# A change to a kernel

A Trainium2 kernel in Tile. Each change is traced through the code before it is run; then its result is given, and at the end why.

## The inputs

From the reference program:

~~~python
D_MODEL = 1024
BATCH = 1
SEQ = 512
DEPTH = 1
CHUNK = 64
CONV_CH = D_MODEL
CONV_WIDTH = 31
SG_WIDTH = D_MODEL
SG_HEADS = 8
SG_HEAD_DIM = SG_WIDTH // SG_HEADS
SG_BLOCK = 128
N_GROUPS = 4
EXPERTS_PER_GROUP = 8
N_EXPERTS = N_GROUPS * EXPERTS_PER_GROUP
TOP_K = 2
D_EXPERT = D_MODEL // 2
EXPERT_BLOCK = 256
IN_COLS = 2 * CONV_CH + 2 * SG_WIDTH + 2 * D_MODEL
EPS = 1e-6
N_HEADS_A = 8
HEAD_DIM_A = 64
N_IDX_HEADS = 16
IDX_DIM = 64
TOPK_MAX = 256
N_HEADS_B = 8
QK_NOPE_DIM = 64
QK_ROPE_DIM = 32
V_DIM_B = 64
Q_LORA = 384
KV_LORA = 256
D_MIX = N_HEADS_A * HEAD_DIM_A + N_HEADS_B * V_DIM_B
D_FF = 2816
ROPE_THETA = 10000.0
Q_BLOCK = 128
PROJ_SIZES = (
    N_HEADS_A * HEAD_DIM_A,
    HEAD_DIM_A,
    HEAD_DIM_A,
    N_IDX_HEADS * IDX_DIM,
    IDX_DIM,
    N_IDX_HEADS,
    Q_LORA,
    KV_LORA,
    QK_ROPE_DIM,
)
D_PROJ = sum(PROJ_SIZES)
_drawn_inputs = setup_inputs
def setup_inputs(seed=0):
    out = dict(first_inputs(seed))
    for name, value in second_inputs(seed + 1).items():
        if name != "x":
            out[name + "_2"] = value
    return out
def setup_inputs(seed=0):
    import zlib
    import numpy as np
    out = dict(_drawn_inputs(seed))
    spreads = {}
    factors = {'conv_ln_g': 2.897,
     'sg_ln_g': 3.708,
     'sg_ln_b': 3.307,
     'b_sg': 4.55,
     'b_router_group': 3.818,
     'b_router_expert': 4.312,
     'g_q_lat_2': 5.801,
     'g_kv_lat_2': 3.269,
     'g_ffn2_2': 3.158}
    for name, (base, spread) in spreads.items():
        noise = np.random.default_rng([zlib.crc32(name.encode()), seed]).standard_normal(out[name].shape)
        drawn = base * np.exp(spread * noise) if base else spread * noise
        out[name] = __import__('jax').numpy.asarray(drawn.astype(out[name].dtype))
    for name, factor in factors.items():
        out[name] = (out[name] * factor).astype(out[name].dtype)
    return out
~~~

## The kernel

This version passes the check below. Parts that the changes do not touch are left out, as marked.

~~~python
import math
from contextlib import ExitStack
import concourse.bass as bass
import concourse.tile as tile
from concourse import mybir
F32 = mybir.dt.float32
F32R = mybir.dt.float32r
I32 = mybir.dt.int32
AF = mybir.ActivationFunctionType
ALU = mybir.AluOpType
AX = mybir.AxisListType.X
DRAM = bass.MemoryType.DRAM
PSUM = bass.MemoryType.PSUM
T, D = 512, 1024
NT = T // 128
ND = D // 128
NE, NG, EG, DE = 32, 4, 8, 512
FF = 2816
NF = FF // 128
CW = 31
EPS = 1e-6
BIG = 1.0e30
TAKEN = -3.0e38
TOPK = 128
CONV_LATER = 2000
FFN_FIRST = 2
# ... lines 27 to 35 stand in the diff
SPLITS = 2
def sequence():
    small = list(range(NBIG, NE))
    seq = list(range(NFIXED))
    for b in range(NFIXED, NBIG):
        seq += [small.pop(0), small.pop(0), b]
    return seq + small
SEQ = sequence()
RAW = 2
SP_LAG = 4
EARLY = 100
# ... lines 47 to 53 stand in the diff
        ("g_kv_lat_2", 2), ("conv_w", 8 * CW)]
VOFF, _o = {}, 0
for _n, _w in VECS:
    VOFF[_n] = _o
    _o += _w
NV = _o
C_ID, C_U, C_IE, C_ID32, C_ID4, C_TOK, C_ONE, C_IDX, NC_ = 0, 128, 256, 288, 320, 324, 328, 456, 457
class Blocks:
# ... lines 62 to 66 left out
class Stream:
    def __init__(self, net, items, loads, ahead):
        self.net, self.items, self.loads, self.ahead = net, items, loads, ahead
        self.raw, self.q, self.nl, self.ns, self.at = {}, [], 0, 0, 0
    def load(self, n):
        while self.nl < min(n, len(self.items)):
            key, fetch, _ = self.items[self.nl]
# ... lines 74 to 78 left out
    def split(self, n):
        while self.ns < min(n, len(self.items)):
            self.load(self.ns + 1)
            key, _, view = self.items[self.ns]
            self.q.append(self.net.wtile(view(self.raw[key])))
            self.ns += 1
    def __next__(self):
        self.at += 1
        self.load(self.at + self.loads)
        self.split(self.at + self.ahead)
        return self.q.pop(0)
class Net:
    def __init__(self, tc, ctx, A, out):
        self.tc, self.nc, self.A, self.out, self.ctx = tc, tc.nc, A, out, ctx
        nc = self.nc
        ec = ctx.enter_context
        self.own = None
# ... lines 96 to 99 left out
        self.wp = ec(tc.tile_pool(name="wp", bufs=3))
# ... lines 101 to 104 left out
        self.x = c.tile([128, ND, T], F32, name="x")
        self.vec = c.tile([128, NV], F32, name="vec")
        nc.scalar.dma_start(self.vec, A["vec"])
        self.cc = c.tile([128, NC_], F32, name="cc")
        nc.scalar.dma_start(self.cc, A["cc"])
        self.ident = self.cc[:, C_ID:C_ID + 128]
        self.ones = c.tile([128, 128], F32, name="ones")
        nc.vector.memset(self.ones, 1.0)
        self.table = self.dr.tile([ROUNDS * 128 * NE, 4], I32, name="table")
        self.ordd = self.dr.tile([1, NE], I32, name="ordd")
        self.hrow = self.dr.tile([T, D], F32, name="hrow")
        self.yrow = self.dr.tile([2 * T, D], F32, name="yrow")
        self.pay = c.tile([128, NT, 2, 4], I32, name="pay")
# ... lines 118 to 123 stand in the diff
    def load_x(self):
        for k in range(ND):
            self.nc.sync.dma_start(self.x[:, k, :], self.A["x"][:, k, :])
    def v(self, name, k):
        o = VOFF[name] + k
        return self.vec[:, o:o + 1]
    def t8(self, shape, dt=F32):
        if self.own is not None:
            return self.take("t8", shape, dt)
        return self.p8.tile(shape, dt, name="t8", tag="t8")
    def t4(self, shape, dt=F32):
        if self.own is not None:
            return self.take("t4", shape, dt)
        return self.p4.tile(shape, dt, name="t4", tag="t4")
    def t2(self, n=512, dt=F32):
        if self.own is not None:
            return self.take("t2", [128, n], dt)
        return self.p2.tile([128, n], dt, name="t2", tag="t2")
    def take(self, tag, shape, dt):
        t = self.own[tag].pop(0)
        if len(shape) == 3:
            t = t.rearrange("p (a b) -> p a b", b=shape[2])
        return t
    def s(self, name, shape, dt=F32, bufs=None):
        return self.sm.tile(shape, dt, name=name, tag=name, bufs=bufs)
    def keep(self, name, shape, dt=F32):
        return self.ph.tile(shape, dt, name=name, tag=name, bufs=1)
# ... lines 151 to 156 stand in the diff
    def hilo(self, hi, lo, src):
        nc = self.nc
        nc.scalar.copy(hi, src)
        nc.vector.tensor_tensor(lo, src, hi.bitcast(F32), op=ALU.subtract)
    def half(self, hi, lo, src, g):
        a = self.nc.scalar.mul(hi, src, g)
        b = self.nc.vector.scalar_tensor_tensor(lo, src, g, hi.bitcast(F32), op0=ALU.mult, op1=ALU.subtract)
        return a, b
    def square(self, acc, src, first, scale=1.0):
        t = acc if first else self.t2()
# ... lines 167 to 169 left out
    def wtile(self, view):
        shape = list(view.shape)
        if self.own is not None:
            wh, wl = (w.rearrange("p a b -> p (a b)").rearrange("p (a b) -> p a b", b=shape[2])
                      for w in self.own["w"].pop(0))
            self.hilo(wh, wl, view)
            return wh, wl
        wh = self.wp.tile(shape, F32R, name="wh", tag="wh")
        wl = self.wp.tile(shape, F32R, name="wl", tag="wl")
        self.hilo(wh, wl, view)
        return wh, wl
    def stream(self, items, loads=4, ahead=2):
        return Stream(self, items, loads, ahead)
    def load8(self, src):
        def f():
            r = self.t8(list(src.shape))
# ... lines 186 to 188 left out
    def load4(self, src):
        def f():
            r = self.t4(list(src.shape))
# ... lines 192 to 197 left out
    def mm3(self, acc, a, b, first, last):
        mm = self.nc.tensor.matmul
        mm(acc, a[1], b[0], start=first, stop=False)
        mm(acc, a[0], b[1], start=False, stop=False)
        mm(acc, a[0], b[0], start=False, stop=last)
    def rsqrt(self, v, n, nm):
# ... lines 204 to 206 left out
        t = self.s("rt", [128, 8])[:, :n]
        r = self.s(nm, [128, n])
# ... lines 209 to 215 left out
    def colsum(self, *sqs):
        p = self.ps()
        for n, sq in enumerate(sqs):
            for i in range(NT):
                self.nc.tensor.matmul(p[:, 2 * i:2 * i + 2], sq[:, i * 128:i * 128 + 128],
                                      self.ones[:, 0:2], start=n == 0 and i == 0, stop=n == len(sqs) - 1,
                                      skip_group_check=True)
        return p[:, 0:8].rearrange("p (a b) -> p a b", b=2)[:, :, 0]
    def rows(self, r):
        p = self.ps()
        for i in range(NT):
            self.nc.tensor.matmul(p[:, i * 128:i * 128 + 128],
                                  r[:, i:i + 1].to_broadcast([128, 128]), self.ident,
                                  start=True, stop=True)
        return p
    def bcast(self, r, nm):
        o = self.keep(nm, [128, 512])
        self.nc.scalar.copy(o, self.rows(r))
        return o
    def sumsq(self, blocks, n, scale=lambda k: 1.0):
        nc = self.nc
        acc = self.t2()
# ... lines 238 to 240 left out
    def rstd(self, accs, n, nm):
# ... lines 242 to 244 left out
        return self.rsqrt(v, NT, nm)
# ... lines 246 to 251 left out
    def rms(self):
        return self.rstd([self.sumsq(lambda k: self.x[:, k, :], ND)], D, "rtok")
    def mixer(self):
        nc, A = self.nc, self.A
        mul, add, sub = ALU.mult, ALU.add, ALU.subtract
# ... lines 257 to 263 left out
        for nm in ("w_sg_out", "w_conv_out", "w_out"):
            items += self.stat_items(nm, A[nm], range(8))
        st = self.stream(items)
        st.split(2)
        self.load_x()
        st.load(4)
        g = lambda k: self.v("norm_mix_g", k)
        sq = self.t2()
        rh, rl = self.blocks(ND, F32R), self.blocks(ND, F32R)
        ws = [st.q.pop(0) for _ in range(2)]
        raw = [self.ps() for _ in range(2 * RAW)]
        for k in range(ND):
# ... lines 276 to 278 left out
            for (wh, wl), acc in zip(ws, raw):
                self.mm3(acc, (wh[:, k], wl[:, k]), (rh[k], rl[k]), k == 0, k == ND - 1)
        st.at += 2
        with self.tc.high_priority(offset=EARLY):
            rbc = self.bcast(self.rstd([sq], D, "rtok"), "rbc")
        for acc in raw[2:]:
            wh, wl = next(st)
            for k in range(ND):
                self.mm3(acc, (wh[:, k], wl[:, k]), (rh[k], rl[k]), k == 0, k == ND - 1)
        xh, xl = self.blocks(ND, F32R), self.blocks(ND, F32R)
        for k in range(ND):
            t = self.t2()
            nc.vector.scalar_tensor_tensor(t, self.x[:, k, :], g(k), rbc, op0=mul, op1=mul)
            self.hilo(xh[k], xl[k], t)
        def proj():
            if raw:
                t = self.t2()
                nc.vector.tensor_tensor(t, raw.pop(0), rbc, op=mul)
                return t
            wh, wl = next(st)
            acc = self.ps()
            for k in range(ND):
                self.mm3(acc, (wh[:, k], wl[:, k]), (xh[k], xl[k]), k == 0, k == ND - 1)
            return acc
        y = self.blocks(ND)
        sm = self.keep("ysum", [128, 512])
        for c in range(ND):
# ... lines 306 to 308 left out
            if c % 3 == 0:
                gps = self.t8([128, 3, 544])
                nc.gpsimd.memset(gps[:, :, 0:32], 0.0)
            gp = gps[:, c % 3, :]
            t2 = self.t2()
            nc.scalar.activation(t2, a2, AF.Sigmoid, bias=self.v("b_in", 8 + c))
            nc.vector.scalar_tensor_tensor(gp[:, 32:544], a1, self.v("b_in", c), t2, op0=add, op1=mul)
# ... lines 316 to 327 left out
        brow = self.t8([128, 2, 1024])
        nc.gpsimd.dma_start(brow[:, 0, :], A["b_v"].partition_broadcast(128))
        nc.gpsimd.dma_start(brow[:, 1, :], A["b_sg"].partition_broadcast(128))
        wsg = self.t8([128, 8, 128])
        nc.gpsimd.dma_start(wsg, A["w_sg"])
        nc.gpsimd.memset(wsg[64:128, :, 0:64], 0.0)
        v2 = [self.t8([128, 2, 1024]) for _ in range(2)]
        V = [v2[i // 2][:, i % 2, :] for i in range(NT)]
        for c in range(4):
            accs = [self.ps() for _ in range(NT)]
            for h in range(2):
                wh, wl = next(st)
                for i in range(NT):
                    tk = slice(i * 128, i * 128 + 128)
                    for k in range(4):
                        kk = 4 * h + k
                        self.mm3(accs[i][:, 0:256], (xh[kk][:, tk], xl[kk][:, tk]), (wh[:, k], wl[:, k]),
                                 kk == 0, kk == ND - 1)
            for i in range(NT):
                cs = slice(c * 256, c * 256 + 256)
                nc.vector.tensor_tensor(V[i][:, cs], accs[i][:, 0:256], brow[:, 0, cs], op=add)
                nc.scalar.activation(V[i][:, cs], V[i][:, cs], AF.Gelu)
        with self.tc.high_priority(offset=-VLN_LATER):
            self.value_norm(V)
            sgb = self.t4([128, 8, 128])
            for j in range(2):
                p = self.ps()
                nc.tensor.matmul(p, self.ones, wsg[:, 4 * j:4 * j + 4, :].rearrange("p h q -> p (h q)"),
# ... lines 356 to 362 left out
        def spatial(h):
            p = self.ps()
            for n in range(NT):
                nc.tensor.matmul(p[:, n * 128:n * 128 + 128], V[n][:, h * 128:h * 128 + 128],
                                 wsg[:, h, :], start=True, stop=True)
            t = self.t2()
            b = sgb[:, h:h + 1, :]
            nc.vector.scalar_tensor_tensor(t.rearrange("p (n q) -> p n q", q=128),
                                           p.rearrange("p (n q) -> p n q", q=128), self.v("sg_ln_g", h),
                                           b.to_broadcast([128, NT, 128]), op0=mul, op1=add)
# ... lines 373 to 385 left out
        def proj2(rh, rl):
            wh, wl = next(st)
            acc = self.ps()
            for k in range(ND):
                self.mm3(acc, (wh[:, k], wl[:, k]), (rh[k], rl[k]), k == 0, k == ND - 1)
            return acc
        mean = rt = acc = None
        for m in range(ND):
            pacc = proj2(sh, sl)
            nc.vector.scalar_tensor_tensor(gb[m], pacc, self.v("b_sg_out", m), gb[m], op0=add, op1=mul)
            if m == LN_AT[0]:
                mean = self.ps()
                nc.tensor.matmul(mean, self.ones, sm, start=True, stop=True)
                for k in range(ND):
                    nc.vector.scalar_tensor_tensor(y[k], mean, -1.0 / D, y[k], op0=mul, op1=add)
                acc = self.sumsq(lambda k: y[k], ND)
            if m == LN_AT[1]:
                rt = self.rstd([acc], D, "rconv")
            if m == LN_AT[2]:
                rc = self.bcast(rt, "rbc")
# ... lines 406 to 429 left out
    def value_norm(self, V):
        nc = self.nc
        mv = self.keep("mv", [128, NT, 2])
        for i in range(NT):
            stt = self.s("bn", [128, 2, 6])
            for h in range(2):
                nc.vector.bn_stats(stt[:, h, :], V[i][:, h * 512:h * 512 + 512])
# ... lines 437 to 442 left out
        for i in range(NT):
            nc.scalar.activation(V[i], V[i], AF.Identity, bias=mr[:, i:i + 1], scale=r[:, i:i + 1])
    def slots(self):
        nc = self.nc
        ini = self.t2(512, I32)
        ini4 = ini.rearrange("p (a c) -> p a c", c=4)
        nc.gpsimd.memset(ini4[:, :, 0:2], OOB)
        nc.gpsimd.memset(ini4[:, :, 2:4], 0)
        for o in range(0, ROUNDS, 4):
            n = min(4, ROUNDS - o)
            nc.gpsimd.dma_start(self.table[o * 128 * NE:(o + n) * 128 * NE, :].rearrange("(p a) c -> p (a c)", p=128),
                                ini[:, 0:n * 128])
        tok = self.cc[:, C_TOK:C_TOK + NT].rearrange("p (i o) -> p i o", o=1)
# ... lines 456 to 463 stand in the diff
            self.nc.gpsimd.memset(self.zero, 0.0)
        self.tc.keep_in_program_order(self.nc.sync.dma_start(self.yrow[j * 128:j * 128 + 128, :], self.zero))
    def router(self):
        nc, W = self.nc, NG + NE
        x4 = self.t8([128, 2, D])
        nc.gpsimd.memset(x4, 0.0)
        self.xts = [x4[:, b, :] for b in range(2)]
        nc.gpsimd.dma_start(self.br, self.A["b_router"].partition_broadcast(128))
        wr = self.t2(ND * W).rearrange("p (k w) -> p k w", k=ND)
# ... lines 473 to 476 left out
        self.hsq = acc = self.t2()
        self.rows_x = rows = [self.t4([128, D]) for _ in range(NT)]
        def step(k):
            self.square(acc, self.x[:, k, :], k == 0)
            for i in range(NT):
                nc.tensor.matmul(lg[:, i * W:i * W + W], self.x[:, k, i * 128:i * 128 + 128], wr[:, k, :],
                                 start=k == 0 and i == 0, stop=k == ND - 1, skip_group_check=True)
            t = self.t2()
# ... lines 485 to 491 left out
    def weights(self, e, ws):
        items = []
        gv, uv, dv = ws
        for kq in range(4):
            for nm, src in (("g", gv), ("u", uv)):
                items.append(((nm, e, kq // 2), self.load8(src[kq // 2]),
# ... lines 498 to 501 left out
    def moe_weights(self, e):
        if isinstance(e, int):
            return [w[e] for w in self.W3]
        return [w[bass.ds(e, 1)].rearrange("o h p k f -> (o h) p k f") for w in self.W3]
    def moe_stream(self):
        A = self.A
        self.W3 = (A["w_gate"], A["w_up"], A["w_down"])
# ... lines 509 to 517 stand in the diff
        for p in SEQ + [None]:
            if p is not None and p < NBIG:
                views += [(("gu"[j], p, kq // 2), slice(2 * (kq % 2), 2 * (kq % 2) + 2))
                          for kq in range(4) for j in range(2)]
            if last is not None and last < NBIG:
                views += [(("d", last, k // 2), slice(k % 2, k % 2 + 1)) for k in range(4)]
            last = p
        self.wviews, self.wat, self.wsplit, self.wnext = views, 0, 0, 0
        self.mload(MOE_MORE[0])
    def mload(self, n):
        while self.wat < min(n, len(self.wkeys)):
            nm, p, h = self.wkeys[self.wat]
            if p not in self.wreg:
                e = p
                if p >= NFIXED:
                    e = self.nc.sync.value_load(self.order[0:1, p:p + 1], min_val=0, max_val=NE - 1)
                self.wreg[p] = self.moe_weights(e)
            self.wraw[nm, p, h] = self.load8(self.wreg[p]["gud".index(nm)][h])()
            self.wat += 1
    def raw_next(self, key):
        self.mload(self.windex[key] + MOE_WINDOW)
# ... lines 539 to 546 left out
    def split_next(self):
        key, _ = self.wviews[self.wnext]
        self.raw_next(key)
        self.wnext += 1
        self.presplit(self.wnext + SPLITS)
        return self.wq.pop(0)
    def moe(self):
        nc, A, tc = self.nc, self.A, self.tc
# ... lines 555 to 560 stand in the diff
            nc.scalar.dma_start(hrow[i * 128:i * 128 + 128, :], rows[i])
        L = self.keep("lg", [128, NT, W])
# ... lines 563 to 570 stand in the diff
            return t.to_broadcast([128, NT, w])
        def red(nm, src, op):
            o = small(nm, 1)
            nc.vector.tensor_reduce(o, src, axis=AX, op=op)
            return o
        def first(nm, src, mx, w, desc):
            e = small(nm, w)
            nc.vector.tensor_tensor(e, src, bc(mx, w), op=ALU.is_equal)
            nc.vector.tensor_tensor(e, e, col(desc, w), op=mul)
            m = red(nm + "m", e, ALU.max)
            nc.vector.tensor_tensor(e, e, bc(m, w), op=ALU.is_equal)
            return e
        G, E = L[:, :, 0:NG], L[:, :, NG:W]
        gm = red("gm", G, ALU.max)
        go = first("go", G, gm, NG, C_ID4)
        nc.vector.tensor_scalar(go, go, -1.0, BIG, op0=add, op1=mul)
        Em = small("Em", NE)
        E4 = E.rearrange("p i (g e) -> p i g e", e=EG)
        M4 = Em.rearrange("p i (g e) -> p i g e", e=EG)
        g4 = go.rearrange("p i (g o) -> p i g o", o=1)
        for i in range(NT):
            nc.vector.tensor_tensor(M4[:, i], E4[:, i], g4[:, i].to_broadcast([128, NG, EG]), op=add)
        gx = small("gx", NG)
        nc.vector.tensor_tensor(gx, G, bc(gm, NG), op=sub)
        nc.scalar.activation(gx, gx, AF.Exp)
        m1 = red("m1", Em, ALU.max)
        o1 = first("o1", Em, m1, NE, C_ID32)
        nc.vector.scalar_tensor_tensor(Em, o1, -2.0 * BIG, Em, op0=mul, op1=add)
        m2 = red("m2", Em, ALU.max)
        d = small("d", 1)
# ... lines 601 to 623 stand in the diff
        nc.vector.reciprocal(gw, gs)
        ds = small("ds", 1)
        nc.vector.tensor_scalar(ds, d, 1.0, None, op0=add)
# ... lines 627 to 660 stand in the diff
        nc.vector.scalar_tensor_tensor(rowr, rk3, CAP - 0.5, all4(big), op0=ALU.is_ge, op1=mul)
        nc.vector.tensor_tensor(rowr, rowr, all4(rank), op=add)
        nc.vector.scalar_tensor_tensor(row, rk3, float(NE), rowr, op0=mul, op1=add)
        payfl = pay.bitcast(F32)
        dest = self.keep("dest", [128, NT, 2], I32)
        for j, o in enumerate((o1, o2)):
            nc.vector.tensor_tensor(tmp, row, o, op=mul)
            rr = red("rr%d" % j, tmp, ALU.add)
            nc.vector.tensor_copy(dest[:, :, j:j + 1], rr)
        nc.vector.tensor_copy(payfl[:, :, 0, 2:3], ds)
        nc.vector.tensor_copy(payfl[:, :, 1, 2:3], d)
        for j in range(2):
            nc.vector.tensor_copy(payfl[:, :, j, 3:4], rt.rearrange("p (i o) -> p i o", o=1))
# ... lines 674 to 683 left out
        cm = self.keep("cm", [128, 4])
        ce = self.keep("ce", [128, NE])
        nc.vector.tensor_scalar(ce, cn[:, 0:NE], CAP + 0.5, None, op0=ALU.is_gt)
        nc.vector.scalar_tensor_tensor(ce, big, 1.0 / NE, ce, op0=mul, op1=mul)
        nc.vector.tensor_tensor(ce, cn[:, 0:NE], ce, op=add)
# ... lines 689 to 693 left out
        rounds = self.keep("rounds", [128, 1], I32)
        nc.vector.tensor_copy(rounds, cm[:, 1:2])
        trow = table.rearrange("(r e) c -> r (e c)", e=NE)
        tabb = self.keep("tabb", [128, NBIG, 4], I32)
        nc.gpsimd.dma_start(tabb.rearrange("p e c -> p (e c)"), trow[0:128, 0:4 * NBIG])
        tab2 = self.keep("tab2", [128, NE, 4], I32)
        for h in range(2):
            nc.gpsimd.dma_start(tab2[64 * h:64 * h + 64].rearrange("p e c -> p (e c)"), trow[0:64, :])
        nc.gpsimd.dma_start(self.ordd, order[0:1, :])
        for p in range(NFIXED, NE):
            tabs[p] = tabb[:, p, :] if p < NBIG else tab2[:, p, :]
        def gather(n):
            p = SEQ[n]
            if p < NBIG:
                self.gather(self.xts[n % 2], tabs[p])
            else:
                self.gather(self.xts[n % 2][0:CAP], tabs[p][0:CAP])
        def up(n):
            p, xt = SEQ[n], self.xts[n % 2]
            if p < NBIG:
                return self.expert_up(self.split_next, self.expert_x(xt), tabs[p])
            return self.small_up(p, self.small_x(xt), tabs[p])
        a = up(0)
        last, ys = [], []
        for n, p in enumerate(SEQ):
            tab = tabs[p]
            aT = self.expert_tr(a) if p < NBIG else self.small_tr(a)
            if n + AHEAD < NE:
                gather(n + AHEAD)
            if n + 1 < NE:
                a = up(n + 1)
            if n == NE - LAST:
                for i in range(NT):
                    ya = self.t8([128, 2, D])
# ... lines 728 to 736 left out
                self.add_rows(ys)
                self.add_small(last)
            if p < NBIG:
                y, tb = self.expert_down(self.split_next, aT, tab), tab
            else:
                y, tb = self.small_down(p, aT, tab), tab[0:CAP]
            if n < NE - LAST:
                nc.gpsimd.indirect_dma_start(yrow, bass.IndirectOffsetOnAxis(ap=tb[:, 1:2], axis=0), y, None,
# ... lines 745 to 751 stand in the diff
    def spill(self, rounds, trow):
        nc, tc = self.nc, self.tc
# ... lines 754 to 773 stand in the diff
        nc, cc = self.nc, self.cc
        mul, add = ALU.mult, ALU.add
        R = slice(0, NE)
        key = self.keep("key", [NE, NE + 1])
        nc.vector.scalar_tensor_tensor(key[:, 0:NE], cn[R, 0:NE], 64.0, cc[R, C_ID32:C_ID32 + NE], op0=mul, op1=add)
        nc.vector.tensor_scalar(key[:, 0:NFIXED], cc[R, C_ID32:C_ID32 + NFIXED], 1.0e6, None, op0=add)
        own = self.keep("own", [NE, NE])
        nc.vector.tensor_tensor(own, key[:, 0:NE], cc[R, C_ID:C_ID + NE], op=mul)
        nc.vector.tensor_reduce(key[:, NE:NE + 1], own, axis=AX, op=add)
        cmp = own
        nc.vector.tensor_scalar(cmp, key[:, 0:NE], key[:, NE:NE + 1], None, op0=ALU.is_gt)
        rp = self.keep("rp", [NE, 1])
        nc.vector.tensor_reduce(rp, cmp, axis=AX, op=add)
        nc.vector.tensor_scalar(own, cc[R, C_IE:C_IE + NE], rp, None, op0=ALU.is_equal)
        p = self.ps()
        nc.tensor.matmul(p[:, 0:NE], cc[R, C_IDX:C_IDX + 1].to_broadcast([NE, 128]), own, start=True, stop=True)
        nc.tensor.matmul(p[:, NE:2 * NE], rp.to_broadcast([NE, 128]), cc[R, C_ID:C_ID + NE], start=True, stop=True,
                         skip_group_check=True)
        nc.vector.tensor_copy(self.order, p[:, 0:NE])
        rank, big = self.keep("rank", [128, NE]), self.keep("big", [128, NE])
        nc.vector.tensor_copy(rank, p[:, NE:2 * NE])
        nc.vector.tensor_scalar(big, rank, NBIG - 0.5, float((128 - CAP) * NE), op0=ALU.is_ge, op1=mul)
        return rank, self.order, big
    def small_x(self, xt):
        nc = self.nc
        p = self.ps()
        for k in range(ND):
            nc.tensor.transpose(p[:, k * CAP:k * CAP + CAP], xt[0:CAP, k * 128:k * 128 + 128],
                                self.ident[0:CAP, 0:CAP])
        xT = self.t2()
        nc.vector.tensor_copy(xT, p)
        return xT
    def small_up(self, e, xT, tab):
        nc = self.nc
        r = tab.bitcast(F32)[:, 3:4]
        p = self.ps()
        for h in range(2):
            ws = [self.raw_next((nm, e, h)) for nm in "gu"]
            for q in range(4):
                k = 4 * h + q
                for j in range(2):
                    nc.tensor.matmul(p[CAP * j:CAP * j + CAP, :], xT[:, k * CAP:k * CAP + CAP], ws[j][:, q, :],
                                     start=k == 0, stop=k == ND - 1)
        sg = self.t2()
        nc.scalar.activation(sg[CAP:128], p[0:CAP], AF.Silu, scale=r[0:CAP])
        a = self.t2()
        nc.vector.scalar_tensor_tensor(a[0:CAP], p[CAP:128], r[CAP:128], sg[CAP:128], op0=ALU.mult, op1=ALU.mult)
        return a
    def small_tr(self, a):
        nc = self.nc
        p = self.ps()
        for k in range(4):
            nc.tensor.transpose(p[:, k * CAP:k * CAP + CAP], a[0:CAP, k * 128:k * 128 + 128],
                                self.ident[0:CAP, 0:CAP])
        aT = self.t2()
        nc.vector.tensor_copy(aT[:, 0:4 * CAP], p[:, 0:4 * CAP])
        return aT
    def small_down(self, e, aT, tab):
        nc = self.nc
        tf = tab.bitcast(F32)
        p = self.ps()
        for h in range(2):
            w = self.raw_next(("d", e, h))
            for q in range(2):
                k = 2 * h + q
                for j in range(2):
                    nc.tensor.matmul(p[CAP * j:CAP * j + CAP, :], aT[:, k * CAP:k * CAP + CAP],
                                     w[:, q, j * 512:j * 512 + 512], start=k == 0, stop=k == 3)
        y = self.t4([128, D])
        for j in range(2):
            nc.scalar.mul(y[0:CAP, j * 512:j * 512 + 512], p[CAP * j:CAP * j + CAP], tf[CAP * j:CAP * j + CAP, 2:3])
        return y[0:CAP]
    def small_rows(self, y, tab):
        nc = self.nc
        sel = self.one_hot(tab)
        both = self.t8([128, 2, D], F32R)
        yT, hi = both[:, 0], both[:, 1]
        nc.scalar.copy(hi[0:CAP], y)
        nc.vector.tensor_tensor(yT[CAP:128], y, hi[0:CAP].bitcast(F32), op=ALU.subtract)
        nc.scalar.copy(yT[0:CAP], y)
        return yT, sel
# ... lines 855 to 857 left out
    def add_block(self, ys, k):
        n = len(ys)
        p = self.ps()
        for j, (yT, sel) in enumerate(ys):
            self.nc.tensor.matmul(p, yT[:, k * 128:k * 128 + 128], sel, start=j == 0, stop=j == n - 1)
        self.nc.vector.tensor_tensor(self.x[:, k, :], self.x[:, k, :], p, op=ALU.add)
    def add_rows(self, ys):
        nc = self.nc
        for i, ya in enumerate(ys):
# ... lines 867 to 873 left out
    def expert_rows(self, y, tab):
        sel = self.one_hot(tab)
        yT = self.t8([128, 2, D], F32R)
        self.hilo(yT[:, 0], yT[:, 1], y)
        return yT, sel
    def one_hot(self, tab):
        nc = self.nc
        tok = self.s("tokf", [128, 1])
        self.tc.keep_in_program_order(
            nc.vector.tensor_scalar(tok, tab[:, 0:1], 1.0 - T, None, op0=ALU.add))
        off = self.s("toff", [128, NT])
        nc.vector.tensor_scalar(off, self.cc[:, C_ID4:C_ID4 + NT], 128.0, tok, op0=ALU.mult, op1=ALU.add)
        sel = self.t2(512, F32R)
        for i in range(NT):
            nc.vector.tensor_scalar(sel[:, i * 128:i * 128 + 128], self.cc[:, C_ONE:C_ONE + 128],
                                    off[:, i:i + 1], None, op0=ALU.is_equal)
        return sel
    def add_experts(self, ys):
        nc = self.nc
        n = 2 * len(ys)
        for k in range(ND):
            p = self.ps()
            for j in range(n):
                yT, sel = ys[j // 2]
                nc.tensor.matmul(p, yT[:, 1 - j % 2, k * 128:k * 128 + 128], sel, start=j == 0, stop=j == n - 1)
            nc.vector.tensor_tensor(self.x[:, k, :], self.x[:, k, :], p, op=ALU.add)
    def gather(self, xt, tab):
        self.nc.gpsimd.indirect_dma_start(xt, None, self.hrow, bass.IndirectOffsetOnAxis(ap=tab[:, 0:1], axis=0),
                                          bounds_check=T - 1, oob_is_err=False)
    def expert_x(self, xt):
        nc = self.nc
        xT = self.t8([128, 2, D], F32R)
        for h in range(2):
            p = self.ps()
            for k in range(4):
                nc.tensor.transpose(p[:, k * 128:k * 128 + 128],
                                    xt[:, (4 * h + k) * 128:(4 * h + k) * 128 + 128], self.ident)
            hs = slice(h * 512, h * 512 + 512)
            self.hilo(xT[:, 0, hs], xT[:, 1, hs], p)
        return xT
    def expert_up(self, st, xT, tab):
        nc = self.nc
        r = tab.bitcast(F32)[:, 3:4]
        pg, pu = self.ps(), self.ps()
        for kq in range(4):
            gw, uw = st(), st()
            for acc, (wh, wl) in ((pg, gw), (pu, uw)):
                for q in range(2):
                    k = 2 * kq + q
                    ks = slice(k * 128, k * 128 + 128)
                    self.mm3(acc, (xT[:, 0, ks], xT[:, 1, ks]), (wh[:, q], wl[:, q]), k == 0, k == ND - 1)
        sg = self.t2()
        nc.scalar.activation(sg, pg, AF.Silu, scale=r)
        a = self.t2()
        self.tc.keep_in_program_order(
            nc.vector.scalar_tensor_tensor(a, pu, r, sg, op0=ALU.mult, op1=ALU.mult))
        return a
    def expert_tr(self, a):
        nc = self.nc
        p = self.ps()
        for k in range(4):
            nc.tensor.transpose(p[:, k * 128:k * 128 + 128], a[:, k * 128:k * 128 + 128], self.ident)
        aT = self.t4([128, 2, 512], F32R)
        self.hilo(aT[:, 0], aT[:, 1], p)
        return aT
    def expert_down(self, st, aT, tab):
        nc = self.nc
        tf = tab.bitcast(F32)
        py = [self.ps(), self.ps()]
        for k in range(4):
            wh, wl = st()
            ks = slice(k * 128, k * 128 + 128)
            for h in range(2):
                hs = slice(h * 512, h * 512 + 512)
                self.mm3(py[h], (aT[:, 0, ks], aT[:, 1, ks]), (wh[:, 0, hs], wl[:, 0, hs]), k == 0, k == 3)
        y = self.t4([128, D])
# ... lines 950 to 952 left out
    def rms2(self):
# ... lines 954 to 957 left out
        nc.vector.tensor_scalar(v, self.colsum(a1), 1.0 / D, EPS, op0=ALU.mult, op1=ALU.add)
        r1 = self.rsqrt(v, NT, "rtok")
        v = self.s("var2", [128, NT])
        nc.vector.scalar_tensor_tensor(v, self.colsum(a2), 1.0 / D, r1, op0=ALU.mult, op1=ALU.mult)
# ... lines 962 to 974 left out
    def ffn_stream(self, wg, wu, wd):
        items = []
        for m in range(NF):
            for nm, w in (("g", wg), ("u", wu)):
                items.append(((nm, m), self.load4(w[m]), (lambda r: r)))
        items += [(("d", m2, j), self.load8(wd[m2][:, k0:k0 + n, :]),
                   (lambda r, h=h: r[:, :, h * 128:h * 128 + 128]))
                  for m2 in range(4) for j, (k0, n) in enumerate(self.KC) for h in range(2)]
        return self.stream(items)
    def ffn(self, st, g, rms, rows, feed=lambda k: None):
        nc = self.nc
        mul, add = ALU.mult, ALU.add
        st.split(2)
        xh, xl = self.blocks(ND, F32R), self.blocks(ND, F32R)
        ab, pairs, rbc = [], {}, None
        ws, accs = [next(st) for _ in range(2)], [self.ps() for _ in range(2)]
        for k in range(ND):
            feed(k)
            self.half(xh[k], xl[k], self.x[:, k, :], g(k))
            for (wh, wl), acc in zip(ws, accs):
                self.mm3(acc, (wh[:, k], wl[:, k]), (xh[k], xl[k]), k == 0, k == ND - 1)
        pairs[0] = accs
        for m in range(NF):
            if m:
                pairs[m] = []
            for j in range(2 if m else 0):
                wh, wl = next(st)
                acc = self.ps()
                for k in range(ND):
                    self.mm3(acc, (wh[:, k], wl[:, k]), (xh[k], xl[k]), k == 0, k == ND - 1)
# ... lines 1005 to 1009 left out
            for q in (list(pairs) if rbc is not None else []):
                accs = pairs.pop(q)
                if q % 2 == 0:
                    ab.append(self.t8([128, 2, 2, 512], F32R))
                t = self.t2()
                nc.vector.tensor_tensor(t, accs[0], rbc, op=mul)
                nc.scalar.activation(t, t, AF.Silu)
                a = self.t2()
# ... lines 1018 to 1020 left out
        for m2 in range(4):
            accs = [self.ps(), self.ps()]
            for k0, n in self.KC:
                for h in range(2):
                    wh, wl = next(st)
                    for k in range(n):
                        kk = k0 + k
                        t = ab[kk // 2]
                        self.mm3(accs[h], (wh[:, k], wl[:, k]), (t[:, 0, kk % 2], t[:, 1, kk % 2]),
# ... lines 1030 to 1039 left out
    def attention(self):
        nc, A = self.nc, self.A
        mul, add, sub = ALU.mult, ALU.add, ALU.subtract
# ... lines 1043 to 1051 left out
        st = self.stream(items)
# ... lines 1053 to 1060 left out
        def proj():
            wh, wl = next(st)
# ... lines 1063 to 1074 left out
        def project(tiles, n):
            accs = {i: self.ps() for i in tiles}
            for h in range(2):
                wh, wl = next(st)
# ... lines 1079 to 1085 left out
        def rotate(accs):
# ... lines 1087 to 1089 left out
            for j, (i, acc) in enumerate(accs.items()):
                t = self.t2()
                a, b = t[:, 0:256], t[:, 256:512]
                def tab(o):
# ... lines 1094 to 1105 left out
            A, B = slice(0, 64), slice(64, 128)
# ... lines 1107 to 1110 left out
        def dots(p, q, h, js, k, e):
            mm = nc.tensor.matmul
# ... lines 1113 to 1117 left out
        rt = self.rms()
# ... lines 1119 to 1125 left out
        nc.vector.tensor_scalar(rti, rt, IDX_SCALE, None, op0=mul)
# ... lines 1127 to 1204 left out
        rk = latent_rstd(sk, 2, "g_kv_lat_2")
# ... lines 1206 to 1234 left out
        def mla_head(h):
            if h % 2 == 0:
                wh, wl = next(st2)
# ... lines 1238 to 1246 left out
            wh, wl = next(st2)
# ... lines 1248 to 1302 left out
    def head_scores(self, score, bias, scale, rs):
        nc = self.nc
        banks = [self.ps() for _ in range(3)]
        where = [(0, 0), (1, 0), (0, 128), (2, 0)]
        P = self.t8([128, 1280])
        mx = self.s("mx", [128, NT], bufs=4)
        nm = self.s("nm", [128, NT], bufs=4)
# ... lines 1310 to 1324 left out
    def head_transpose(self, P, copy):
        nc = self.nc
        tb = [self.ps() for _ in range(3)]
# ... lines 1328 to 1354 left out
    def heads(self, kind, lag=2):
        P, V, S, R = {}, {}, {}, {}
# ... lines 1357 to 1382 left out
def layout(inputs):
# ... lines 1384 to 1391 left out
    A = {}
# ... lines 1393 to 1396 left out
    cc = np.zeros((128, NC_), np.float32)
# ... lines 1398 to 1414 left out
        A[n] = chunks(g[n], 256)
# ... lines 1416 to 1474 left out
    A = {k[3:]: nc.dram_tensor(k, v.shape, mybir.dt.from_np(v.dtype), kind="ExternalInput").ap()
         for k, v in arrays.items()}
# ... lines 1477 to 1481 left out
~~~

## The check

Each version is built for the chip and then run in the instruction-level simulator with its race detector on. The run must end, and the outputs must be finite and agree with the reference within bounds. A version can fail by a data race, a semaphore race, a deadlock, NaN or inf, wrong values, a read of memory that it has not written, or a refusal by the build. The simulator fills memory that was never written with NaN and refuses most reads of bytes that still belong to an earlier tile. Tile gives a tile its slot at its first write; tiles of one tag take their slots in the order in which the code first writes them, while other ready work may be reordered; a deadlock over slots is found when the kernel is built. The race detector takes semaphore waits and drains, with what follows from them, as order. Queue order serves between TensorE's matmuls and transposes, except in the row-tile case below; on another engine it does not order a compute instruction's write after an earlier compute instruction's read, whatever the distance. It also counts as data races, when nothing orders them, two engines on one PSUM bank and 32-partition quadrant, reads included; two matmuls from different row tiles of one tiling mode into one bank and quadrant; and two Pool instructions in which different Q7 cores both read or both write the same 16 partitions, the cores being counted from each operand's start partition. A wait on an engine's compute instruction covers its earlier compute instructions. Most reads of SBUF or PSUM bytes last written under another tensor's name are refused, padding included.

## Change 1, to the kernel above

~~~diff
--- before.py
+++ after.py
@@ -27,9 +27,9 @@
 VLN_LATER = 150
 LN_AT = (1, 4, 5)
 OUT_AT = (2, 5, 8, 11)
-NFIXED, NBIG, CAP = 3, 7, 64
+NFIXED, NBIG, CAP = 2, 6, 64
 ROUNDS = (T + CAP) // 128 + 1
-MOE_WINDOW = 12
+MOE_WINDOW = 13
 MOE_MORE = {0: 8, 3: 9, 5: 10, 6: 11, 7: 12}
 LAST = 3
 AHEAD = 2
@@ -47,7 +47,8 @@
 NI, HA, HB = 16, 8, 8
 IDX_SCALE = (NI * 64) ** -0.5
 OOB = 1 << 20
-FAR = 4096
+FAR = 2 * T
+SPILL_AT = 22
 VECS = [("norm_mix_g", 8), ("b_in", 48), ("conv_b", 8), ("conv_ln_g", 8), ("conv_ln_b", 8),
         ("b_conv_out", 8), ("b_sg_out", 8), ("b_out", 8), ("norm_ffn_g", 8), ("sg_ln_g", 8), ("sg_ln_b", 8), ("norm_final_g", 8),
         ("g_ffn1_2", 8), ("g_mix_2", 8), ("g_ffn2_2", 8), ("g_final_2", 8), ("g_q_lat_2", 3),
@@ -118,6 +119,7 @@
         self.br = c.tile([128, NG + NE], F32, name="br")
         self.order = c.tile([128, NE], I32, name="order")
         self.payf = c.tile([128, NT, NFIXED, 4], F32, name="payf")
+        self.payi = c.tile([128, NT, 2], F32R, name="payi")
         self.g12 = c.tile([128, ND], F32, name="g12")
         o1, o2 = VOFF["norm_final_g"], VOFF["g_ffn1_2"]
         nc.vector.tensor_tensor(self.g12, self.vec[:, o1:o1 + ND], self.vec[:, o2:o2 + ND], op=ALU.mult)
@@ -151,6 +153,8 @@
     def phase(self):
         return self.tc.tile_pool(name="ph", bufs=1)
     def ps(self):
+        if self.own is not None:
+            return self.take("ps", [128, 512], F32)
         return self.pp.tile([128, 512], F32, name="ps", tag="ps")
     def blocks(self, n, dt=F32, w=512):
         return Blocks([self.t8([128, 2048], dt) for _ in range(-(-n * w // 2048))], n, w)
@@ -456,8 +460,7 @@
         for j in range(2):
             nc.vector.tensor_copy(self.pay[:, :, j, 0:1], tok)
             nc.vector.tensor_scalar(self.pay[:, :, j, 1:2], tok, float(j * T), None, op0=ALU.add)
-        for e in range(NFIXED):
-            nc.vector.tensor_scalar(self.payf[:, :, e, 0:1], tok, -float(FAR), None, op0=ALU.add)
+        nc.vector.tensor_scalar(self.payi, tok.to_broadcast([128, NT, 2]), -float(FAR), None, op0=ALU.add)
     def clear(self, j):
         if j == 0:
             self.zero = self.t4([128, D])
@@ -509,9 +512,9 @@
         self.wreg, self.wraw, self.wq = {}, {}, []
         self.wkeys = []
         for n, p in enumerate(SEQ):
-            self.wkeys += [("gu"[j], p, h) for h in range(2) for j in range(2)]
-            if n:
-                self.wkeys += [("d", SEQ[n - 1], h) for h in range(2)]
+            gu = [("gu"[j], p, h) for h in range(2) for j in range(2)]
+            d = [("d", SEQ[n - 1], h) for h in range(2)] if n else []
+            self.wkeys += d + gu if n == NFIXED else gu + d
         self.wkeys += [("d", SEQ[-1], h) for h in range(2)]
         self.windex = {k: i for i, k in enumerate(self.wkeys)}
         views, last = [], None
@@ -555,6 +558,10 @@
         mul, add, sub = ALU.mult, ALU.add, ALU.subtract
         W = NG + NE
         lg, rows = self.lg, self.rows_x
+        two = self.keep("ur", [128, 256], F32R)
+        ur, er = two[:, 0:128], two[:, 128:256]
+        nc.gpsimd.tensor_copy(ur, self.cc[:, C_U:C_U + 128])
+        nc.gpsimd.tensor_copy(er, self.ones)
         rt = self.rstd([self.hsq], D, "rtok")
         hrow, yrow, table, pay, payf = self.hrow, self.yrow, self.table, self.pay, self.payf
         for i in range(NT):
@@ -563,8 +570,10 @@
         for i in range(NT):
             nc.vector.scalar_tensor_tensor(L[:, i, :], lg[:, i * W:i * W + W], rt[:, i:i + 1], self.br,
                                            op0=mul, op1=add)
+        four = self.t2().rearrange("p (a i e) -> p a i e", i=NT, e=NE)
+        where = {"Em": 0, "o1": 1, "o2": 2, "P": 3}
         def small(nm, w, dt=F32):
-            return self.keep(nm, [128, NT, w], dt)
+            return four[:, where[nm]] if nm in where else self.keep(nm, [128, NT, w], dt)
         def col(off, w):
             return self.cc[:, off:off + w].rearrange("p (o w) -> p o w", o=1).to_broadcast([128, NT, w])
         def bc(t, w):
@@ -601,23 +610,41 @@
         nc.vector.tensor_tensor(d, m2, m1, op=sub)
         nc.scalar.activation(d, d, AF.Exp)
         o2 = first("o2", Em, m2, NE, C_ID32)
-        O = small("O", NE)
+        O = small("O", NE, F32R)
         nc.vector.tensor_tensor(O, o1, o2, op=add)
-        P = small("P", NE)
-        nc.vector.memset(P[:, 0, :], 0.0)
-        for i in range(1, NT):
-            nc.vector.tensor_tensor(P[:, i, :], P[:, i - 1, :], O[:, i - 1, :], op=add)
+        Of = O.bitcast(F32)
         rk = self.ps()
-        fl = "p i e -> p (i e)"
-        nc.tensor.matmul(rk[:, 0:128], self.cc[:, C_U:C_U + 128], O.rearrange(fl), start=True, stop=False)
-        nc.tensor.matmul(rk[:, 0:128], self.ones, P.rearrange(fl), start=False, stop=True)
+        mm = nc.tensor.matmul
+        mm(rk[:, 0:128], ur, O.rearrange("p i e -> p (i e)"), start=True, stop=False, skip_group_check=True)
+        mm(rk[:, 128:160], er, O[:, NT - 1, :], start=False, stop=False, skip_group_check=True)
+        for i in range(NT - 1):
+            n = NT - i
+            mm(rk[:, 32 * i + 32:160].rearrange("p (a e) -> p a e", e=NE), er,
+               O[:, i:i + 1, :].to_broadcast([128, n, NE]), start=False, stop=i == NT - 2, skip_group_check=True)
         rk3 = rk[:, 0:128].rearrange("p (i e) -> p i e", e=NE)
-        cn = self.ps()
-        for o, lhs, rhs in ((0, self.ones, None), (NE, None, self.ones[:, 0:2])):
-            for j, t in enumerate((O, P)):
-                t = t[:, NT - 1, :]
-                nc.tensor.matmul(cn[0:32 if o else 128, o:o + (2 if o else NE)], t if o else lhs, rhs if o else t,
-                                 start=j == 0, stop=j == 1, skip_group_check=True)
+        cn = rk[:, 128:160]
+        fx = slice(0, NFIXED)
+        at = small("at", NFIXED)
+        nc.vector.scalar_tensor_tensor(at, rk3[:, :, fx], 1.0, Of[:, :, fx], op0=add, op1=mul)
+        tabs, sels = {}, {}
+        def fixed(e):
+            sel = sels[e] = self.t2(512, F32R).rearrange("p (i s) -> p i s", s=128)
+            nc.vector.tensor_tensor(sel, col(C_ONE, 128), bc(at[:, :, e:e + 1], 128), op=ALU.is_equal)
+            p = self.ps()
+            for i in range(NT):
+                mm(p[:, 0:2], sel[:, i, :], self.payi[:, i, :], start=i == 0, stop=i == NT - 1)
+            tabs[e] = self.keep("tabf%d" % e, [128, 4], I32)
+            nc.vector.tensor_scalar(tabs[e][:, 0:1], p[:, 0:1], float(FAR), None, op0=add)
+        def fixed2(e):
+            p = self.ps()
+            for i in range(NT):
+                mm(p[:, 0:3], sels[e].bitcast(F32)[:, i, :], payf[:, i, e, 0:3], start=i == 0, stop=i == NT - 1)
+            nc.vector.tensor_scalar(tabs[e][:, 1:2], p[:, 0:1], float(FAR), None, op0=add)
+            nc.vector.tensor_copy(tabs[e].bitcast(F32)[:, 2:4], p[:, 1:3])
+        for e in range(NFIXED):
+            fixed(e)
+            self.gather(self.xts[e], tabs[e])
+        rank, order, big = self.ranks(cn)
         gs = small("gs", 1)
         nc.vector.tensor_reduce(gs, gx, axis=AX, op=ALU.add)
         gw = small("gw", 1)
@@ -627,34 +654,16 @@
         nc.vector.reciprocal(ds, ds)
         nc.vector.tensor_tensor(ds, ds, gw, op=mul)
         nc.vector.tensor_tensor(d, ds, d, op=mul)
-        fx = slice(0, NFIXED)
-        at = small("at", NFIXED)
-        nc.vector.scalar_tensor_tensor(at, rk3[:, :, fx], 1.0, O[:, :, fx], op0=add, op1=mul)
-        pf = [payf[:, :, :, c] for c in range(4)]
-        nc.vector.scalar_tensor_tensor(pf[1], o2[:, :, fx], float(T), pf[0], op0=mul, op1=add)
-        f2 = pf[3]
-        nc.vector.tensor_tensor(f2, o2[:, :, fx], bc(d, NFIXED), op=mul)
-        nc.vector.tensor_tensor(pf[2], o1[:, :, fx], bc(ds, NFIXED), op=mul)
-        nc.vector.tensor_tensor(pf[2], pf[2], f2, op=add)
-        nc.vector.tensor_copy(pf[3], rt.rearrange("p (i o) -> p i o", o=1).to_broadcast([128, NT, NFIXED]))
-        tabs = {}
-        def fixed(e):
-            sel = self.t2().rearrange("p (i s) -> p i s", s=128)
-            nc.vector.tensor_tensor(sel, col(C_ONE, 128), bc(at[:, :, e:e + 1], 128), op=ALU.is_equal)
-            p = self.ps()
-            for i in range(NT):
-                nc.tensor.matmul(p[:, 0:4], sel[:, i, :], payf[:, i, e, :], start=i == 0, stop=i == NT - 1)
-            tab = self.keep("tabf%d" % e, [128, 4], I32)
-            nc.vector.tensor_scalar(tab[:, 0:2], p[:, 0:2], float(FAR), None, op0=add)
-            nc.vector.tensor_copy(tab.bitcast(F32)[:, 2:4], p[:, 2:4])
-            tabs[e] = tab
-        fixed(0)
-        self.gather(self.xts[0], tabs[0])
-        rank, order, big = self.ranks(cn)
-        for e in range(1, NFIXED):
-            fixed(e)
-            if e < AHEAD:
-                self.gather(self.xts[e], tabs[e])
+        pf = [payf[:, :, :, c] for c in range(3)]
+        nc.vector.tensor_scalar(pf[0], o2[:, :, fx], float(T), None, op0=mul)
+        nc.vector.tensor_tensor(pf[0], pf[0], self.payi.bitcast(F32)[:, :, 0:1].to_broadcast([128, NT, NFIXED]), op=add)
+        nc.vector.tensor_tensor(pf[2], o2[:, :, fx], bc(d, NFIXED), op=mul)
+        nc.vector.tensor_tensor(pf[1], o1[:, :, fx], bc(ds, NFIXED), op=mul)
+        nc.vector.tensor_tensor(pf[1], pf[1], pf[2], op=add)
+        nc.vector.tensor_copy(pf[2], rt.rearrange("p (i o) -> p i o", o=1).to_broadcast([128, NT, NFIXED]))
+        for e in range(NFIXED):
+            fixed2(e)
+        P = small("P", NE)
         rowr, row, tmp = P, Em, P
         def all4(t):
             return t.rearrange("p (o e) -> p o e", o=1).to_broadcast([128, NT, NE])
@@ -745,7 +754,7 @@
                                              bounds_check=2 * T - 1, oob_is_err=False)
             else:
                 last.append(self.small_rows(y, tab))
-            if n == NE - 2:
+            if n == SPILL_AT:
                 self.spill(rounds, trow)
             self.presplit(self.wnext + SPLITS)
         self.last = last[LAST - 1:]
@@ -754,20 +763,23 @@
         nr = nc.values_load(rounds[0:1, 0:1], min_val=1, max_val=ROUNDS)
         with tc.For_i(1, nr, 1) as b:
             with tc.For_i(0, NE, 1) as p:
+                A, B, C = (self.t8([128, 2048], dt) for dt in (F32R, F32, F32))
+                P, Q = self.t2(), self.t2()
+                G, Y = self.t4([128, 1024], F32R), self.t4([128, 1024])
+                U, V = ([self.wp.tile([128, 2, 512], F32R, name=nm, tag=nm) for nm in ("wh", "wl")] for _ in range(2))
+                X, Z = self.ps(), self.ps()
+                self.own = {"t8": [A, B, C, B, C, B, C, A], "t4": [G, Y], "t2": [P, Q, G[:, 0:512]],
+                            "w": [U, V] * 6, "ps": [X, Z, X, Z, X, X, Z] + [X, Z] * 4}
                 tb = self.keep("tabx", [128, 4], I32)
                 nc.sync.dma_start(tb, trow[bass.ds(b * 128, 128), bass.ds(p * 4, 4)])
                 eb = self.keep("eb", [1, 1], I32)
                 nc.sync.dma_start(eb, self.ordd[:, bass.ds(p, 1)])
                 e = nc.sync.value_load(eb, min_val=0, max_val=NE - 1)
-                A, B, C = (self.t8([128, 2048], dt) for dt in (F32R, F32, F32))
-                P, Q = self.t2(), self.t2()
-                G, Y = self.t4([128, 1024], F32R), self.t4([128, 1024])
-                U, V = ([self.wp.tile([128, 2, 512], F32R, name=nm, tag=nm) for nm in ("wh", "wl")] for _ in range(2))
-                self.own = {"t8": [A, B, C, B, C, B, C, A], "t4": [G, Y], "t2": [P, Q, G[:, 0:512]],
-                            "w": [U, V] * 6}
                 st = self.stream(sum(self.weights(0, self.moe_weights(e)), []), 0, 0)
-                self.gather(self.xts[0], tb)
-                aT = self.expert_tr(self.expert_up(st.__next__, self.expert_x(self.xts[0]), tb))
+                xt = B[:, 0:D]
+                nc.vector.memset(xt, 0.0)
+                self.gather(xt, tb)
+                aT = self.expert_tr(self.expert_up(st.__next__, self.expert_x(xt), tb))
                 self.add_experts([self.expert_rows(self.expert_down(st.__next__, aT, tb), tb)])
                 self.own = None
     def ranks(self, cn):
~~~

### Trace

1. Hunks in order.
 - Constants: `NFIXED, NBIG` go 3,7 to 2,6. `MOE_WINDOW` is 13, `FAR` is 1024, and `SPILL_AT = 22` is new.
 - `payi` [128,4,2] F32R is a new constant tile.
 - `ps()` takes from `own` inside the spill.
 - `slots` writes `payi` instead of column 0 of `payf`.
 - `wkeys` puts d before gu at n == 2.
 - `moe` adds `ur`, `er` (F32R). `Em`, `o1`, `o2`, `P` share one t2 tile, `four`.
 - Ranks and counts go into one bank, `rk`. `fixed` is split into `fixed` and `fixed2`.
 - The spill moves from n = 30 to n = 22, gathers into `B`, and takes two PSUM tiles of its own.

2. Sequence. With 2 and 6, `small` is 6..31. SEQ is 0,1, then 6,7,2, 8,9,3, 10,11,4, 12,13,5, then 14..31. That is 2+12+18 = 32 entries. The last big expert is at n = 13. `tabs` gets 0 and 1 from `fixed`, 2..5 from `tabb`, and 6..31 from `tab2`. Every entry has a writer.

3. Key order. Positions are gu0 0-3, gu1 4-7, d0 8-9, d1 10-11, gu of expert 6 12-15. Is `order` needed before `ranks` writes it? `MOE_MORE` stops at 12, so it loads keys 0..11, all fixed. `up(0)` calls `raw_next` with index 0, so `mload(13)` reaches key 12 and its `value_load`. In the printed code this follows `self.ranks(cn)`. The omitted router lines may hold a `presplit`; none is printed. Consumption takes gu of 6 before d1, and `wraw` is keyed by name, so the swapped load order does not swap data.

4. The `rk` bank. The first matmul has start=True on columns 0:128 and clears the bits of the whole bank. `rk[:, 128:160]` with start=False then finds clear bits and overwrites, as the Trainium skill's PSUM page states.
 - i=0: columns 32:160, width 128, `O[:,0]` repeated 4 times.
 - i=1: columns 64:160, width 96, 3 copies.
 - i=2: columns 96:160, width 64, 2 copies.
 Block 3 receives O0+O1+O2 and the count columns receive O3+O0+O1+O2. These equal the old P prefix and total. Columns 0:32 see no stop=True; the PSUM page says the last flag has no observable effect, and `skip_group_check=True` stands on all of them. TensorE completes its matmuls in order. The values are 0/1 and the sums stay in fp32.

5. Operands of these matmuls. `ur` and `er` are written by `nc.gpsimd.tensor_copy` from SBUF to SBUF as F32R, before use, and the sources `cc` and `ones` are written at setup. `O` is written as F32R by the vector engine and read through `Of` as F32 for `at`. Both matmul operands are F32R. GpSimd touches no PSUM here.

6. Is `payi` exact? `tok - 1024` lies in -1024..-513, integers of at most 11 bits, and `sel` is one-hot, so each product is a single small integer. The smaller `FAR` lessens the bits needed. An empty slot yields 0 + 1024: above `T - 1` in the gather, and above `2 * T - 1` = 1023 in the scatter, so both skip it. Empty slots stay empty.

7. `fixed2` columns. `pf[0]` = o2*512 + (tok-1024), `pf[1]` = the gate, and `pf[2]` is first scratch and then `rt`. The matmul reads `payf[..., 0:3]`, all written. `p[:, 0:1]` + 1024 is tok or tok+512. `p[:, 1:3]` goes to table columns 2 and 3, the weight and rstd that `tf[..., 2:3]` and `[:, 3:4]` read. Column 3 of `payf` is unwritten and unread. `payi` has its writer in `slots`.

8. The t2 tile `four`: 4·4·32 = 512 floats. `Em`, `o1`, `o2`, `P` use disjoint quarters. `P` is no longer read before `rowr` writes it. `four` lives until `dest`, beside two `sels` tiles. Both `sels` are released by `fixed2`, which needs no later t2 tile; nothing printed forms a cycle. `at` keeps its own tile.

9. `ranks(cn)` reads `cn[R, 0:NE]`, and `cn` is now [128,32] exactly. Later printed reads use `cn[:, 0:NE]`. The old columns NE:NE+2 have no printed reader; lines 689 to 693 are left out.

10. Spill at n = 22. What is live? `a` of n = 23 is. `gather(24)` has already filled `xts[0]`, so the old gather into `xts[0]` would overwrite live rows. The changed code uses `xt = B[:, 0:D]` with a memset first, so rows skipped by the bounds check are zero. `expert_x` takes A and reads B. Weight loads then take C? The list is A,B,C,B,C,B,C,A: after A the loads take B,C, B,C, then B,C for down, then A for the rows. B is rewritten only behind the transposes that read it, which Tile orders.

11. PSUM in the spill: `expert_x` X,Z; up X,Z; transpose X; down X,Z; eight of `add_experts` alternate X,Z. That is 15, and the list holds 7+8 = 15. pg in X is read by Silu before `expert_tr` rewrites X. X is again free once `hilo` has read it. Repeats reach tracked tiles.

12. t8 slots at the spill. After the last d key of n = 22, `mload(i+13)` leaves keys i+1..i+12: gu of n=24, d of 23, gu of 25, d of 24. These are 12 tiles; x4 makes 13, and A, B, C make 16. The pool's depth is on an omitted line. No wp tile is pending, since all views were consumed by n = 13. With fewer than 16 t8 slots the loop could not get its tiles. `ffn` alone holds 11 `ab` tiles plus 4 of `xh`, `xl` and further loads, so a depth near 16 is plausible but not shown.

13. Sums into `x`. The spill at 22 adds its experts, and the yrow and `last` additions follow at n = 31 and after. `hrow`, the table and `ordd` are complete by 22. Addition order alters only rounding. `wreg[SEQ[25]]` stays live over the loop as a value from `value_load`, like `nr` itself.

14. Weighing: no certain fault is found. The riskiest new access is the spill's set of three t8 tiles amid 12 prefetched ones, which only the omitted depth can settle. The riskiest data change, the gather beside the live `xts[0]`, is closed by `xt = B[:, 0:D]` and its memset. A pass is the likelier forecast, with a slot deadlock or an early `order` read as the remainder.

Verdict before the run: it passes the check (chance of passing: 73 in 100).

### Result

The version passed the check.

## Why change 1 passed

A near version read memory that it had not written, or went out of bounds:

~~~text
RuntimeError: Attempt to read data for sbuf tensor order_91 (id: 12) accessed memory that's uninitialized
~~~

From that version to this one:

~~~diff
--- before.py
+++ after.py
@@ -513,7 +513,7 @@
         self.wkeys = []
         for n, p in enumerate(SEQ):
-            self.wkeys += [("gu"[j], p, h) for h in range(2) for j in range(2)]
-            if n:
-                self.wkeys += [("d", SEQ[n - 1], h) for h in range(2)]
+            gu = [("gu"[j], p, h) for h in range(2) for j in range(2)]
+            d = [("d", SEQ[n - 1], h) for h in range(2)] if n else []
+            self.wkeys += d + gu if n == NFIXED else gu + d
         self.wkeys += [("d", SEQ[-1], h) for h in range(2)]
         self.windex = {k: i for i, k in enumerate(self.wkeys)}
@@ -617,5 +617,5 @@
         mm = nc.tensor.matmul
         mm(rk[:, 0:128], ur, O.rearrange("p i e -> p (i e)"), start=True, stop=False, skip_group_check=True)
-        mm(rk[:, 128:160], er, O[:, NT - 1, :], start=True, stop=False, skip_group_check=True)
+        mm(rk[:, 128:160], er, O[:, NT - 1, :], start=False, stop=False, skip_group_check=True)
         for i in range(NT - 1):
             n = NT - i
~~~

The place most easily broken is the read of `self.order`. With `NFIXED` 2, the third entry of `SEQ` is expert position 6, whose load goes through `value_load(self.order[0:1, p:p + 1]...)`. `MOE_MORE` ends at 12, so early `mload` calls take at most keys 0 to 11, before `ranks` writes `self.order`.

In the near version the keys ran gu 0 at 0-3, gu 1 at 4-7, d 0 at 8-9, gu 6 at 10-13. Key 10 falls below both `6: 11` and `7: 12`, so the read was issued before any write. The message names `order_91` as uninitialized. Tile cannot make a read wait for a write that the code makes later.

`self.wkeys += d + gu if n == NFIXED else gu + d` puts d 1 at 10-11 and gu 6 at 12-15. Key 12 then waits for `mload(13)` from `up(0)`, after `self.ranks(cn)`. The kernel before change 1 had position 2 at keys 10-13, which is below its `NFIXED` of 3 and needs no `order`. That the early calls after `self.mload(MOE_MORE[0])` use the values of `MOE_MORE` is likely; those call lines are left out. The deciding rule comes from the code and the message.

The other differing line, `start=False` on columns 128:160, guards the partial sums of `rk`: by the Trainium skill's PSUM page a second `start=True` there clears the bank's written bits. The message does not concern it.

On a chip. No chip run of this version is shown, and a pass in the simulator leaves that open.

The trace in hindsight. The forecast was right. Step 3 decided it: it placed gu of expert 6 at keys 12-15 and the early loads at "keys 0..11, all fixed", and recounting confirms both. Step 4 also closed the bank risk, with `start=False` on the count columns. Step 3 left a doubt about an early `presplit` in omitted lines, step 9 one about omitted readers of `cn`, and step 12 guessed the t8 depth as "plausible but not shown", with its sum of 12 + 1 + 3 = 16 correct. The pass settles that no slot deadlock occurs in the build and no early `order` read in the simulator.

To carry over. When a change lowers how many experts are fixed or reorders a prefetch list, recount the list index of the first key that needs a computed value, and compare it with every prefetch limit reached before that value is written.
